# A change to a kernel

A Trainium2 kernel in Tile. Each change is traced through the code before it is run; then its result is given, and at the end why.

## The inputs

From the reference program:

~~~python
D_MODEL = 1024
BATCH = 1
SEQ = 1024
DEPTH = 2
HEAD_DIM = 64
ROT_DIM = HEAD_DIM // 4
ROPE_THETA = 500000.0
A_HEADS = (D_MODEL // 2) // (2 * HEAD_DIM)
B_HEADS = (D_MODEL // 2) // HEAD_DIM
KV_LORA = D_MODEL // 4
IDX_HEADS = 4
IDX_DIM = 64
TOPK_MAX = 256
QBLOCK = 128
C_WIDTH = D_MODEL // 2
CONV_W = 3
POOL_WINDOWS = (2, 4, 8, 16)
POOL_WIDTH = D_MODEL // 2
POOL_GROUP = POOL_WIDTH // len(POOL_WINDOWS)
MEM_LEN = 256
X_HEADS = 4
X_HEAD_DIM = D_MODEL // 8
D_FF = 4 * D_MODEL
EPS = 1e-6
N_EVEN = (DEPTH + 1) // 2
N_ODD = DEPTH // 2
EVEN_SPLITS = (A_HEADS * 2 * HEAD_DIM, A_HEADS * 2 * HEAD_DIM, A_HEADS * 2 * HEAD_DIM,
               B_HEADS * HEAD_DIM, KV_LORA, IDX_HEADS * IDX_DIM, IDX_DIM, IDX_HEADS)
EVEN_IN = sum(EVEN_SPLITS)
ODD_SPLITS = (C_WIDTH, C_WIDTH, C_WIDTH, POOL_WIDTH)
ODD_IN = sum(ODD_SPLITS)
kernel_name = 'hybrid_diff_dsa_conv_pool_trunk'
~~~

The reference program's inputs, by name, type and shape:

~~~text
x: float32 [1, 1024, 1024]
mem: float32 [1, 256, 1024]
positions: int32 [1, 1024]
g_mix: float32 [2, 1024]
g_xattn: float32 [2, 1024]
g_mem: float32 [2, 1024]
g_mlp: float32 [2, 1024]
wq_x: float32 [2, 1024, 512]
wkv_x: float32 [2, 1024, 1024]
gq_x: float32 [2, 128]
gk_x: float32 [2, 128]
wo_x: float32 [2, 512, 1024]
w_up: float32 [2, 1024, 4096]
w_down: float32 [2, 4096, 1024]
w_in_e: float32 [1, 1024, 2628]
gq_a: float32 [1, 64]
gk_a: float32 [1, 64]
lam_q1: float32 [1, 64]
lam_k1: float32 [1, 64]
lam_q2: float32 [1, 64]
lam_k2: float32 [1, 64]
g_sub_a: float32 [1, 128]
g_kv_b: float32 [1, 256]
w_kv_up_b: float32 [1, 256, 1024]
gq_b: float32 [1, 64]
gk_b: float32 [1, 64]
g_kidx: float32 [1, 64]
w_out_e: float32 [1, 1024, 1024]
w_in_o: float32 [1, 1024, 2048]
conv_w: float32 [1, 3, 512]
w_pool: float32 [1, 4, 128, 128]
pool_scale: float32 [1, 512]
w_out_o: float32 [1, 1024, 1024]
~~~

## The kernel

This version passes the check below. Parts that the changes do not touch are left out, as marked.

~~~python
from contextlib import ExitStack
import numpy as np
import concourse.bass as bass
import concourse.tile as tile
from concourse import mybir
from concourse.masks import make_identity
F32 = mybir.dt.float32
F32R = mybir.dt.float32r
BF = mybir.dt.bfloat16
I32 = mybir.dt.int32
AF = mybir.ActivationFunctionType
ALU = mybir.AluOpType
# ... lines 13 to 15 left out
P = 128
D = 1024
S = 1024
NC = D // P
NT = S // P
# ... lines 21 to 25 left out
NF = 16
GP = 4
# ... lines 28 to 44 left out
def body(tc, x, mem, positions, g_mix, g_xattn, g_mem, g_mlp, wq_x, wkv_x, gq_x, gk_x,
# ... lines 46 to 50 left out
    V = nc.vector
# ... lines 52 to 57 left out
    def pool(name, space=None, st=top, bufs=1, **kw):
        if space is not None:
            kw["space"] = space
        return st.enter_context(tc.tile_pool(name=name, bufs=bufs, **kw))
# ... lines 62 to 78 left out
    row = 0
# ... lines 80 to 94 left out
    def split(src, H, L, scale=None, E=None):
        if scale is None:
            act(H, src, AF.Copy)
            (E or V).tensor_sub(L, src, H.bitcast(F32))
        else:
            act(H, src, AF.Copy, scale=scale)
            V.scalar_tensor_tensor(L, src, scale, H.bitcast(F32), op0=ALU.mult, op1=ALU.subtract)
    def zero(o, like):
        V.tensor_scalar(o, like, BIG, 0.0, op0=ALU.is_gt, op1=ALU.mult)
    def mm3(ps, a, b, first, last, more=False):
        (aH, aL), (bH, bL) = a, b
        nc.tensor.matmul(ps, aH, bH, start=first, stop=False, skip_group_check=more)
        nc.tensor.matmul(ps, aH, bL, start=False, stop=False, skip_group_check=more)
        nc.tensor.matmul(ps, aL, bH, start=False, stop=last, skip_group_check=more)
    def newton(o, v, y, t, eps):
        V.scalar_tensor_tensor(t, v, eps, y, op0=ALU.add, op1=ALU.mult)
        V.scalar_tensor_tensor(t, t, -0.5, y, op0=ALU.mult, op1=ALU.mult)
        V.scalar_tensor_tensor(o, t, 1.5, y, op0=ALU.add, op1=ALU.mult)
# ... lines 113 to 118 left out
    xTd = dr.tile([NC, P, S], F32, name="xTd")
    qkvd = dr.tile([S, 8, 3, P], F32, name="qkvd")
    mkvd = dr.tile([2, 2, P, 1024], F32, name="mkvd")
    ud = dr.tile([2, NF, 7, P, 512], F32, name="ud")
    def mk_w(st, n):
        wp = pool("wp", st=st, reuse_waits="tile")
        def wraw(name):
            return wp.tile([P, 1024], F32, name=name, tag="wr", bufs=2)
        def wpair(name):
            return (wp.tile([P, 1024], F32R, name=name + "h", tag="wh", bufs=n),
                    wp.tile([P, 1024], F32R, name=name + "l", tag="wl", bufs=n))
        def wunit(src, a, b, name, E=None, HL=None):
            raw = wraw(name + "r")
            nc.sync.dma_start(raw[:, :a * b].rearrange("p (a b) -> p a b", a=a), src)
            if HL is None:
                HL = wpair(name)
            H, L = HL
            split(raw[:, :a * b], H[:, :a * b], L[:, :a * b], E=E)
            return (H[:, :a * b].rearrange("p (a b) -> p a b", a=a),
                    L[:, :a * b].rearrange("p (a b) -> p a b", a=a))
        return wunit, wraw, wpair
    def kcols(w, c0, n):
        return w.rearrange("(c p) n -> p c n", p=P)[:, :, c0:c0 + n]
# ... lines 142 to 156 left out
    p1 = ExitStack()
    lp = pool("p1", st=p1)
# ... lines 159 to 161 left out
    opp = pool("op1", st=p1)
    psp = pool("ps1", PSUM, st=p1)
    wunit, _, _ = mk_w(p1, 4)
    def mm(name):
        return psp.tile([P, 512], F32, name=name, tag="mm", bufs=8)
    def op(name):
        return opp.tile([P, HW_], F32R, name=name, tag="op", bufs=32)
    def tmp(name, dt=F32):
        return lp.tile([P, 512], dt, name=name, tag="tmp", bufs=4)
# ... lines 171 to 176 left out
    def widx_in(k0, k1):
        widx.append(wunit(kcols(w_in_e[0], 2304, 324)[:, k0:k1, :], k1 - k0, 324, "wi", V))
    pg = mm("pg")
# ... lines 180 to 193 left out
    xg = [[None] * NC for _ in range(2)]
    def prep_x(hf):
        for c in range(NC):
            ps = mm("xtp")
            for i in range(4):
                nc.tensor.transpose(ps[:, i * P:(i + 1) * P], xs[4 * hf + i][:, c * P:(c + 1) * P], ident)
            H, L = op("xgH"), op("xgL")
            split(ps, H, L, gc("g_mix", c))
            xg[hf][c] = (H, L)
            xc = tmp("xc")
# ... lines 204 to 208 left out
            yield 0.9
# ... lines 210 to 216 left out
    def idx_proj(hf, prep):
        ps = [mm("pidx") for _ in range(4)]
        for c in range(NC):
            next(prep)
            H, L = xg[hf][c]
            wH, wL = widx[c // 3]
            for i in range(4):
                sl = slice(i * P, (i + 1) * P)
                mm3(ps[i][:, :324], (H[:, sl], L[:, sl]), (wH[:, c % 3, :], wL[:, c % 3, :]), c == 0, c == NC - 1)
            yield 2.5
# ... lines 227 to 232 left out
    pg = mm("pg")
# ... lines 234 to 237 left out
    def rope(E, v, t0, nt, nh, tag):
# ... lines 239 to 243 left out
        if n > 64:
            ts_ = [tmp("rp")[:, :n] for i in range(4)]
# ... lines 246 to 271 left out
    V.tensor_scalar(nn, nn, MAGIC, None, op0=ALU.add)
    V.tensor_scalar(nn, nn, MAGIC, None, op0=ALU.subtract)
    for cc, src in ((c1, ang), (c2, rr), (c3, rr), (c4, rr)):
        V.scalar_tensor_tensor(rr, nn, -cc, src, op0=ALU.mult, op1=ALU.add)
    V.tensor_scalar(rr, rr, 0.5, None, op0=ALU.mult)
    r2 = lp.tile([P, NT, 8], F32, name="r2", tag="qky", bufs=4)
    V.tensor_mul(r2, rr, rr)
    def horner(o, cs):
        V.tensor_scalar(o, r2, cs[-1], cs[-2], op0=ALU.mult, op1=ALU.add)
        for cc in cs[-3::-1]:
            V.tensor_mul(o, o, r2)
            V.tensor_scalar(o, o, cc, None, op0=ALU.add)
# ... lines 284 to 289 left out
    V.scalar_tensor_tensor(sinT, nn, 2.0, rr, op0=ALU.mult, op1=ALU.mult)
    V.scalar_tensor_tensor(cosT, nn, -2.0, nn, op0=ALU.mult, op1=ALU.mult)
    V.tensor_scalar(cosT, cosT, 1.0, None, op0=ALU.add)
# ... lines 293 to 308 left out
    V.tensor_reduce(le[:, 0:1], l1, axis=AX.X, op=ALU.add)
    V.tensor_reduce(le[:, 1:2], l3, axis=AX.X, op=ALU.add)
    act(le, le, AF.Exp)
    V.tensor_sub(lam, le[:, 0:1], le[:, 1:2])
    V.tensor_scalar(lam, lam, LAM_INIT, -1.0, op0=ALU.add, op1=ALU.mult)
# ... lines 314 to 317 left out
    def idx_fin(hf):
        sl = slice(4 * hf, 4 * hf + 4)
        kiv = idxs[:, sl, 256:320]
        ksq = tmp("ksq")[:, :256].rearrange("p (a b) -> p a b", a=4)
        act(ksq, kiv, AF.Square)
        V.tensor_reduce(ki_ms[:, sl], ksq, axis=AX.X, op=ALU.add)
# ... lines 324 to 329 left out
    def kit(hf):
        ps = mm("kitp")
# ... lines 332 to 354 left out
    COL = {i: k for k, i in enumerate(DV + AC)}
    ND = len(DV)
    kact = sm("kact", [P, NS])
    def topk():
# ... lines 359 to 366 left out
        def q_tr(t):
            qs, qT = qTs[t]
            for j in range(2):
                ps = mm("qitp")
# ... lines 371 to 378 left out
        yield 10.
        kit(1)
        q_tr(2)
        yield 1.
        for t in range(2, NT):
# ... lines 384 to 386 left out
            for k0 in range(0, ext, 512):
# ... lines 388 to 390 left out
                dst = iview(t)[:, k0:k0 + kn]
                for h in range(4):
                    ps = mm("isc")
# ... lines 394 to 396 left out
                    rl = tmp("rl")
                    act(rl[:, :kn], ps[:, k0 - m0:k0 - m0 + kn], AF.Relu)
                    wi = idxs[:, t, 320 + h:321 + h]
                    if h == 0:
                        V.tensor_scalar(dst, rl[:, :kn], wi, None, op0=ALU.mult)
                    else:
                        V.scalar_tensor_tensor(dst, rl[:, :kn], wi, dst, op0=ALU.mult, op1=ALU.add)
# ... lines 404 to 408 left out
                    yield 0.6
# ... lines 410 to 413 left out
        yield 1.
        for i in range(NS):
            c = COL[i]
            V.tensor_scalar(jnk()[:, :EXT[i + 2]], iview(i + 2), 0.0, None, op0=ALU.is_ge, op1=ALU.add,
# ... lines 418 to 420 left out
            yield 1.
        V.tensor_scalar(sgn, cnt, float(TOPK), None, op0=ALU.is_lt)
        V.tensor_mul(krow, sgn, kext)
        V.tensor_scalar(krow, krow, float(TOPK), None, op0=ALU.add)
        V.tensor_scalar(sgn, sgn, -2.0, 1.0, op0=ALU.mult, op1=ALU.add)
        V.scalar_tensor_tensor(kact, krow, -2.0, kact, op0=ALU.mult, op1=ALU.add)
        for i in range(NS):
            c = COL[i]
            E = G if i % 2 else V
            E.tensor_scalar(iview(i + 2), iview(i + 2), sgn[:, c:c + 1], 1.0, op0=ALU.mult, op1=ALU.mult)
            yield 0.6
        for b in range(30, -1, -1):
# ... lines 433 to 438 left out
            for i in DV:
                c = COL[i]
                V.tensor_scalar(jnk()[:, :EXT[i + 2]], iview(i + 2), cf_[:, c:c + 1], None,
                                op0=ALU.is_ge, op1=ALU.add, accum_out=cnt[:, c:c + 1])
            yield 4.2
# ... lines 444 to 447 left out
        for i in AC:
# ... lines 449 to 453 left out
            V.tensor_tensor_reduce(far, far, iview(t), op0=ALU.add, op1=ALU.min, scale=1.0, scalar=BIG,
                                   accum_out=xthr[:, c:c + 1])
            yield 1.5
        V.tensor_copy(xthr[:, :ND], thr[:, :ND])
        V.tensor_mul(xthr, xthr, sgn)
        for i in range(NS):
# ... lines 460 to 463 left out
            E = G if i % 2 else V
            E.tensor_scalar(v, v, sgn[:, c:c + 1], 1.0, op0=ALU.mult, op1=ALU.mult)
            yield 0.6
        for i in range(NS):
# ... lines 468 to 474 left out
            V.tensor_scalar(gt, v, th, None, op0=ALU.is_gt, op1=ALU.add, accum_out=cnt[:, c:c + 1])
            V.tensor_scalar(eq, v, th, None, op0=ALU.is_equal)
            V.tensor_tensor_scan(v, eq, eq, 0.0, op0=ALU.add, op1=ALU.bypass)
            yield 1.5
            V.tensor_scalar(need[:, c:c + 1], cnt[:, c:c + 1], -1.0, float(TOPK), op0=ALU.mult, op1=ALU.add)
            V.scalar_tensor_tensor(eq, v, need[:, c:c + 1], eq, op0=ALU.is_le, op1=ALU.mult)
            V.scalar_tensor_tensor(gt, gt, -1.0, eq, op0=ALU.add, op1=ALU.add)
            yield 1.5
            act(bias[:, EOFF[t]:EOFF[t] + ext], gt, AF.Copy, scale=-NEG)
            yield 0.5
        tap("bias", bias)
    def w_in(c0, name):
        return lambda E: [wunit(kcols(w_in_e[0], c0, 256)[:, 4 * i:4 * i + 4, :], 4, 256, name, E) for i in range(2)]
    def proj(w, name, evac):
        for t in range(NT):
            hf, i = divmod(t, 4)
            sl = slice(i * P, (i + 1) * P)
            ps = mm(name)[:, :256]
            for c in range(NC):
                H, L = xg[hf][c]
                wH, wL = w[c // 4]
                mm3(ps, (H[:, sl], L[:, sl]), (wH[:, c % 4, :], wL[:, c % 4, :]), c == 0, c == NC - 1)
            evac(ps, t)
            yield 2.6
# ... lines 499 to 501 left out
    def qk_block(mmf, g, j, tabs, h0, scl):
        def run(w):
            ms = lp.tile([P, NT, 4], F32, name="msq", tag="msq", bufs=2)
            def evac(ps, t):
                pv = ps.rearrange("p (h e) -> p h e", h=4)
                sq = lp.tile([P, 4, 64], F32, name="sq", tag="sq", bufs=2)
                act(sq, pv, AF.Square, scale=scl[:, t:t + 1])
                y = lp.tile([P, 4, 64], F32, name="qky", tag="qky", bufs=4)
                V.tensor_mul(y, pv, g[:, None, :].to_broadcast([P, 4, 64]))
                V.tensor_reduce(ms[:, t, :], sq, axis=AX.X, op=ALU.add)
                rope(G, y[:, None, :, :], t, 1, 4, "q")
                nc.sync.dma_start(qkvd[t * P:(t + 1) * P, h0 // 2:h0 // 2 + 2, j, :],
                                    y.rearrange("p (a b) e -> p a (b e)", a=2))
            yield from mmf(w, evac)
            rsqrt(mf, ms, my, mt, 1.0 / 64)
            for tab, k in tabs:
                V.scalar_tensor_tensor(tab[:, :, h0:h0 + 4], mf, k, scl[:, :, None].to_broadcast([P, NT, 4]),
                                       op0=ALU.mult, op1=ALU.mult)
        return run
    def v_block(mmf, u0, scl):
        def run(w):
            def evac(ps, t):
                y = lp.tile([P, 256], F32, name="vy", tag="qky", bufs=4)
                act(y, ps, AF.Copy, scale=scl[:, t:t + 1])
                nc.sync.dma_start(qkvd[t * P:(t + 1) * P, u0:u0 + 2, 2, :],
                                    y.rearrange("p (a b) -> p a b", a=2))
            yield from mmf(w, evac)
        return run
# ... lines 530 to 534 left out
    def ck_block(w):
        ckT.extend([(aux(f"ckH{i}", F32R), aux(f"ckL{i}", F32R)) for i in range(2)])
        todo = []
        def ck_tr():
            t, ck = todo.pop(0)
            ps2 = mm("cktp")
            for j in range(2):
                nc.tensor.transpose(ps2[:, j * P:(j + 1) * P], ck[:, j * P:(j + 1) * P], ident)
            for j in range(2):
                split(ps2[:, j * P:(j + 1) * P], ckT[j][0][:, t * P:(t + 1) * P],
# ... lines 545 to 553 left out
        yield from proj(w, "pck", evac)
# ... lines 555 to 559 left out
    def kv_load():
        for j in range(2):
            H, L = aux("kvH", F32R), aux("kvL", F32R)
            wunit(w_kv_up_b[0, j * P:(j + 1) * P, :].rearrange("p (a n) -> p a n", a=1), 1, D, "kv", G, (H, L))
            kvw.append((H, L))
    def kvproj(c0):
        def f(_, evac):
            for t in range(NT):
                sl = slice(t * P, (t + 1) * P)
                ps = mm("pkv")[:, :256]
                for j in range(2):
                    mm3(ps, (ckT[j][0][:, sl], ckT[j][1][:, sl]), tuple(z[:, c0:c0 + 256] for z in kvw[j]),
                        j == 0, j == 1)
                evac(ps, t)
                yield 0.65
# ... lines 575 to 586 left out
    def mem_tr(l):
        mo = mos[l]
        big = [(aux("mH", F32R), aux("mL", F32R)) for _ in range(2)]
        for c in range(0, NC, 2):
            ps = mm("memtp")
# ... lines 592 to 595 left out
            H, L = big[c // 4]
            for d_ in range(2):
                s_ = slice(256 * d_, 256 * d_ + 256)
                o_ = slice(256 * ((c + d_) % 4), 256 * ((c + d_) % 4) + 256)
                split(ps[:, s_], H[:, o_], L[:, o_], gc("g_mem", l * NC + c + d_))
                mo.append((H[:, o_], L[:, o_]))
    def w_mk(l, h):
        return lambda E: wunit(kcols(wkv_x[l], h * P, P), NC, P, "wk", E)
    def w_mv(l, n):
        return lambda E: [wunit(kcols(wkv_x[l], 512 + n * 256, 256)[:, 4 * i:4 * i + 4, :], 4, 256, "wv", E)
# ... lines 606 to 609 left out
    def mk_block(l, h):
        def run(w):
            if h == 0 and l == 0:
                mem_tr(0)
            mo = mos[l]
            ps = mm("mk")[:, :256]
            for c in range(NC):
                mm3(ps, (w[0][:, c, :], w[1][:, c, :]), mo[c], c == 0, c == NC - 1)
            kk = lp.tile([P, 256], F32, name="mkk", tag="qky", bufs=4)
            sq = lp.tile([P, 256], F32, name="mks", tag="qky", bufs=4)
            act(kk, ps, AF.Copy)
            act(sq, ps, AF.Square)
            def tail():
                pm = mm("mkm")[:, :256]
                nc.tensor.matmul(pm, ones_h, sq, start=True, stop=True)
                y = tmp("mky")[:, :256]
                t2 = tmp("mkt")[:, :256]
                rsqrt(sq, pm, y, t2)
                V.scalar_tensor_tensor(kk, kk, gkq[:, l:l + 1], sq, op0=ALU.mult, op1=ALU.mult)
                nc.sync.dma_start(mkvd[l, 0, :, h * 256:(h + 1) * 256], kk)
            while mtail:
                mtail.pop(0)()
            mtail.append(tail)
            yield 2.6
        return run
    def mv_block(l, n):
        def run(w):
            if n == 1 and l == 0:
                mem_tr(1)
            mo = mos[l]
            for i in range(2):
                ps = mm("mv")[:, :256]
                for c in range(NC):
                    H, L = mo[c]
                    sl = slice(i * P, (i + 1) * P)
                    mm3(ps, (H[:, sl], L[:, sl]), (w[c // 4][0][:, c % 4, :], w[c // 4][1][:, c % 4, :]),
                        c == 0, c == NC - 1)
                vv = tmp("mvv")[:, :256]
                while mtail:
                    mtail.pop(0)()
                act(vv, ps, AF.Copy)
                nc.sync.dma_start(mkvd[l, 1, :, i * 512 + n * 256:i * 512 + (n + 1) * 256], vv)
                yield 2.6
        return run
# ... lines 654 to 670 left out
    def all_blocks():
# ... lines 672 to 674 left out
        for b in range(len(blocks)):
            first.append(("b", b))
            for t in range(NT):
                order.append(("b", b))
                if 1 <= b < 5 and t in (1, 3, 6):
                    m = next(mi)
# ... lines 681 to 685 left out
        w, gens = {}, {}
        def ask():
            nonlocal room
            while first and size[first[0]] <= room:
                k = first.pop(0)
# ... lines 691 to 693 left out
        for k in order:
            if k not in gens:
                gens[k] = (blocks if k[0] == "b" else mems)[k[1]][1](w[k])
            v = next(gens[k])
            left[k] -= 1
            if not left[k]:
                drain(gens[k])
# ... lines 701 to 704 left out
            if k == ("b", 8) and left[k] < 4:
                load(lambda: aux("tok0")[:, :768].rearrange("p (t j e) -> p t j e", t=2, j=3))
            if k[0] == "b" and k[1] >= 7:
                weave(iter((v,)), kv, 1.4)
            yield v
    toks = []
    pairs_ = iter([(u, pr) for u in range(8) for pr in range(4)])
    def load(mk):
        u, pr = next(pairs_, (None, None))
        if u is not None:
            tk = mk()
            nc.sync.dma_start(tk.rearrange("p t j e -> p t (j e)"),
                              qkvd[pr * 256:(pr + 1) * 256, u].rearrange("(t p) j e -> p t (j e)", p=P))
            toks.append(tk)
    def all_kv():
        for run in kvs:
            yield from run(None)
# ... lines 722 to 727 left out
    next(ab)
# ... lines 729 to 736 left out
    p1.close()
    class Stage:
        def __init__(self, gain, row, late=False):
            self.gain, self.row, self.late = gain, row, late
            self.xg = [[None] * NC for _ in range(2)]
            self.rb = [None, None]
            self.acc = [None, None]
        def operand(self, hf, c):
            H, L = op("xgH"), op("xgL")
            split(xT[c][:, hs[hf]], H, L, gc(self.gain, self.row * NC + c))
            self.xg[hf][c] = (H, L)
        def chunk(self, hf, c):
            src = xT[c][:, hs[hf]]
            if not (self.late and hf):
# ... lines 751 to 754 left out
            else:
                sq = tmp("sq")
                act(sq, src, AF.Square)
                G.tensor_add(self.acc[hf], self.acc[hf], sq)
        def fin(self, hf):
            if self.rb[hf] is None:
                ps = mm("ms")
                nc.tensor.matmul(ps, ones_d, self.acc[hf], start=True, stop=True)
                rb = here[1].tile([P, HW_], F32, name="rb", tag="rb", bufs=2)
                y, t2 = tmp("rby"), tmp("rbt")
                rsqrt(rb, ps, y, t2)
                self.rb[hf] = rb
            return self.rb[hf]
        def cols(self, hf):
            if self.rb[hf] is None:
                ps = mm("msc")
# ... lines 771 to 773 left out
                rb, rb2, y, t2 = [lp3.tile([P, 4], F32, name=nm, tag=nm, bufs=2) for nm in ("rbc", "rbc2", "qy", "qt")]
                V.tensor_copy(rb2, ps[:, :4])
                rsqrt(rb, rb2, y, t2)
# ... lines 777 to 779 left out
    def out_proj(wsrc, opnd, K, nxt, ncol, E=None):
        per = ncol // P
        ws = {}
        def wl(n):
            g = n // per
            if g not in ws:
                kk = 1024 // ncol
                ws[g] = [wunit(kcols(wsrc, g * ncol, ncol)[:, i * kk:(i + 1) * kk, :], min(K, kk), ncol, "wo", E)
                         for i in range((K + kk - 1) // kk)]
            kk = 1024 // ncol
            return lambda k: tuple(z[:, k % kk, (n % per) * P:(n % per + 1) * P] for z in ws[g][k // kk])
        def half(hf):
            for n in range(NC):
                if NC // per > 4 and hf and n == 0:
                    ws.clear()
                w = wl(n)
                ps = mm("op")
                for k in range(K):
                    mm3(ps, w(k), opnd[hf][k], k == 0, k == K - 1)
                V.tensor_add(xT[n][:, hs[hf]], xT[n][:, hs[hf]], ps)
                nxt.chunk(hf, n)
                yield 0.64 * K
        half.load = wl
        return half
    mixo = [[None] * NC for _ in range(2)]
    s1 = Stage("g_xattn", 0, True)
    wout = out_proj(w_out_e[0], mixo, NC, s1, P)
    p2 = ExitStack()
    up = pool("p2", st=p2, reuse_waits="tile", side="right")
    p2a = ExitStack()
    ua = pool("p2a", st=p2a, reuse_waits="tile")
    psp2 = pool("ps2", PSUM, st=p2, reuse_waits="tile")
    def pm2(name):
        return psp2.tile([P, 512], F32, name=name, tag="mm", bufs=4)
# ... lines 814 to 816 left out
    gsub = up.tile([P, 1], F32, name="gsub")
    eps_1 = up.tile([P, P], F32, name="eps_1")
# ... lines 819 to 821 left out
    def prep(u, E=G):
        U = units[u] = {}
        U["kq"] = [ua.tile([P, 2, S], F32R, name=nm, tag=f"{nm}{u % 2}") for nm in ("kqH", "kqL")]
        U["v"] = up.tile([P, NT, 2, P], F32R, name="v", tag=f"v{u % 2}")
        vH, vL = [U["v"][:, :, i, :] if u < 4 else U["v"][:, :, :, 64 * i:64 * i + 64] for i in range(2)]
        for pr in range(4):
            tk = toks.pop(0)
            load(lambda: ua.tile([P, 2, 3, P], F32, name="tok", tag="tok", bufs=3))
# ... lines 830 to 835 left out
            yield
# ... lines 837 to 840 left out
            split(ps.rearrange("p (j n) -> p j n", j=2), *[z[:, :, 256 * pr:256 * pr + 256] for z in U["kq"]])
            yield
    steps = [(u, t) for u in range(8) for t in (range(NT) if u < 7 else (6, 7, 4, 5, 2, 3, 0, 1))]
    st_ = {}
    def scores(i):
        u, t = steps[i]
        ext = EXT[t]
        T = st_[i] = dict(p=[])
        for nm in ("mx", "nb", "su"):
            T[nm] = up.tile([P, 2], F32, name=nm, tag=nm, bufs=4)
        kq = units[u]["kq"]
        T["p"] = [up.tile([P, 1024], F32, name="p", tag="p", bufs=9) for c in range(2)]
        mx2 = up.tile([P, 2], F32, name="mx2", tag="mx2", bufs=2) if ext > 512 else None
        for k0 in range(0, ext, 512):
# ... lines 855 to 857 left out
            for n, (a, b) in enumerate(((0, 0), (0, 1), (1, 0))):
# ... lines 859 to 864 left out
            for c in range(2):
                V.tensor_tensor_reduce(T["p"][c][:, k0:k0 + kn], ps[:, c, :kn], mask, op0=ALU.add, op1=ALU.max,
# ... lines 867 to 870 left out
    def exps(i):
        u, t = steps[i]
# ... lines 873 to 877 left out
    def norms(i):
        u, t = steps[i]
# ... lines 880 to 882 left out
        if u < 4:
            dg = DG.setdefault((u, t // 2), None) if t % 2 else up.tile([P, 2, P], F32, name="dg", tag="dg", bufs=3)
# ... lines 885 to 891 left out
        else:
            V.reciprocal(ri, ri)
            for c, p_ in enumerate(T["p"]):
# ... lines 895 to 897 left out
    def combine(i):
        u, t = steps[i]
        T, ext = st_[i], EXT[t]
        if u < 4 and t not in COMB:
            p0, p1_ = T["p"]
            V.scalar_tensor_tensor(p0[:, :ext], p1_[:, :ext], T["su"][:, 1:2], p0[:, :ext],
                                   op0=ALU.mult, op1=ALU.add)
    PT = {}
    PB = {4: 12, 2: 4}
    def groups(i):
        u, t = steps[i]
        return [(h, k0) for h in range(1 if u < 4 else 2) for k0 in range(0, t + 1, 4)]
    def transp(i, h, k0):
        u, t = steps[i]
# ... lines 912 to 914 left out
        if key not in PT:
            kp = min(4, 2 * j + 2 - k0)
            PT[key] = tuple(up.tile([P, kp, 256], F32R, name=nm, tag=f"PT{kp}", bufs=PB[kp]) for nm in ("PH", "PL"))
# ... lines 918 to 921 left out
        ps = pm2("ptp")
# ... lines 923 to 926 left out
        split(sv, PT[key][0][:, :kn, qsl], PT[key][1][:, :kn, qsl])
    def values(i):
        u, t = steps[i]
# ... lines 930 to 936 left out
        dst = mix[u][:, j * 256:(j + 1) * 256]
        if isA:
            for k in range(kn):
                pH, pL = PT[(u, j, 0, k // 4 * 4)]
                mm3(po[:, :256], (v[:, k, 0, :], v[:, k, 1, :]), (pH[:, k % 4, :], pL[:, k % 4, :]),
                    k == 0, k == kn - 1)
            act(dst, po[:, :256], AF.Copy)
        else:
            for h in range(2):
                hs_ = slice(256 * h, 256 * h + 256)
                for k in range(kn):
                    for n, z in enumerate(PT[(u, j, h, k // 4 * 4)]):
# ... lines 949 to 951 left out
                act(dst[here, :], po[here, hs_], AF.Copy)
                V.tensor_add(dst[here, :], dst[here, :], po[there, hs_])
        if isA:
            scr = up.tile([P, 3, 256], F32, name="scr", tag="scr", bufs=2)
            sq, y, t2 = scr[:, 0, :], scr[:, 1, :], scr[:, 2, :]
            G.tensor_mul(sq, dst, dst)
            def fin():
                pn = pm2("an")[:, :256]
                nc.tensor.matmul(pn, ones_h, sq, start=True, stop=False)
                dg = DG.pop((u, j))
# ... lines 962 to 965 left out
                V.tensor_mul(t2, pn, y)
                G.tensor_mul(t2, t2, y)
                G.tensor_scalar(t2, t2, -0.5, 1.5, op0=ALU.mult, op1=ALU.add)
                G.tensor_mul(sq, t2, y)
                V.scalar_tensor_tensor(dst, dst, gsub, sq, op0=ALU.mult, op1=ALU.mult)
# ... lines 971 to 975 left out
    NSTEP = len(steps)
    for i in range(NSTEP + 4):
        if i < NSTEP and i % NT == 0:
            u = steps[i][0]
# ... lines 980 to 982 left out
        if i == NSTEP:
            p2a.close()
            wunit, wraw, wpair = mk_w(top, 4)
            wout.load(0)
            wout.load(1)
# ... lines 988 to 995 left out
        if 0 <= i - 3 < NSTEP and steps[i - 3][1] % 2:
# ... lines 997 to 1001 left out
        next(pg_, None)
        if fins and fins[0][0] <= i - 2:
            fins.pop(0)[1]()
        for h, k0 in gs[nh_:]:
            transp(i - 2, h, k0)
    while fins:
        fins.pop(0)[1]()
    for u in range(8):
        tap(f"mix{u}", mix[u][:, :1024])
    p2.close()
# ... lines 1012 to 1017 left out
    def stage_pool(name, ntmp=6):
        if here[0] is not None:
            here[0].close()
        here[0] = ExitStack()
        here[1] = pool(name, st=here[0], reuse_waits="tile")
        here[2] = ntmp
        return here[1]
    stage_pool("mixout")
    def mm(name):
        return psp3.tile([P, 512], F32, name=name, tag="mm", bufs=8)
    def op(name):
        return opp3.tile([P, HW_], F32R, name=name, tag="op", bufs=40)
    def opf(name):
        return opp3.tile([P, HW_], F32, name=name, tag="op", bufs=40)
    def tmp(name, dt=F32):
        return here[1].tile([P, 512], dt, name=name, tag="tmp", bufs=here[2])
    hs = [slice(0, HW_), slice(HW_, S)]
    xT = [xp.tile([P, S], F32, name=f"xT{c}") for c in range(NC)]
    def x_load(hf, c):
        nc.sync.dma_start(xT[c][:, hs[hf]], xTd[c, :, hs[hf]])
    def mix_split(hf, c):
        H, L = op("mxH"), op("mxL")
        split(mix[c][:, hs[hf]], H, L, E=G if c % 2 else V)
        mixo[hf][c] = (H, L)
    for c in range(NC):
        mix_split(0, c)
        x_load(0, c)
        if c == 3:
            wout.load(2)
    for c, _ in enumerate(wout(0)):
# ... lines 1048 to 1050 left out
    for c in range(NC):
        tap(f"xa{c}", xT[c])
    def cross(l, s, nxt):
        stage_pool(f"cross{l}")
        scale = float(P) ** -0.5
        wq = [wunit(kcols(wq_x[l], h * P, P), NC, P, "wq") for h in range(4)]
        mkv = [[(op("mkvH"), op("mkvL")) for _ in range(2)] for _ in range(2)]
        o = [[None] * 4 for _ in range(2)]
        U = [dict() for _ in range(8)]
        def queries(k, c0, c1):
            hf, h = divmod(k, 4)
            u = U[k]
            if c0 == 0:
                u["ps"] = mm("q")
            for c in range(c0, c1):
                mm3(u["ps"], (wq[h][0][:, c, :], wq[h][1][:, c, :]), s.xg[hf][c], c == 0, c == NC - 1)
            if c1 == NC:
                HL = aux("qHL", F32R)
                u["q"] = (HL[:, :512], HL[:, 512:1024])
                split(u["ps"], *u["q"])
                u["sq"] = tmp("qsq")
                act(u["sq"], u["ps"], AF.Square)
        def norm(k):
            hf = k // 4
            u = U[k]
            rb, rb2 = s.cols(hf)
            pn = mm("qn")
            for t in range(4):
                nc.tensor.matmul(pn[:, t:t + 1], u["sq"][:, t * P:(t + 1) * P], ones_h[:, 0:1], start=True, stop=True)
            f, ms, y, t2 = [lp3.tile([P, 4], F32, name=nm, tag=nm, bufs=2) for nm in ("qf", "qm", "qy", "qt")]
            V.tensor_mul(ms, pn[:, :4], rb2)
            rsqrt(f, ms, y, t2)
            V.scalar_tensor_tensor(f, f, scale, rb, op0=ALU.mult, op1=ALU.mult)
            u["f"] = f
        def scores(k):
            hf, h = divmod(k, 4)
            u = U[k]
            mx = lp3.tile([P, 4], F32, name="xmx", tag="xmx", bufs=2)
            su = lp3.tile([P, 4], F32, name="xsu", tag="xsu", bufs=2)
            kk = tuple(z[:, (h % 2) * 256:(h % 2) * 256 + 256] for z in mkv[0][h // 2])
            pss = []
            for tp in range(2):
                ps = mm("xlg")
                for i in range(2):
                    tsl = slice((2 * tp + i) * P, (2 * tp + i + 1) * P)
                    mm3(ps[:, i * 256:(i + 1) * 256], tuple(z[:, tsl] for z in u["q"]), kk, True, True)
                V.tensor_reduce(mx[:, 2 * tp:2 * tp + 2], ps.rearrange("p (t k) -> p t k", t=2), axis=AX.X, op=ALU.max)
                pss.append(ps)
            u["sm"] = mx, su, pss
        def soft(k):
            u = U[k]
# ... lines 1102 to 1116 left out
        def transp(k):
            u = U[k]
            u["PT"] = []
            for j in range(2):
                ps = mm("xtp")
# ... lines 1122 to 1124 left out
                HL = (op("PH"), op("PL"))
                split(ps, *HL)
                u["PT"].append(HL)
        def values(k):
            hf, h = divmod(k, 4)
            ps = mm("xo")
            for j in range(2):
                mm3(ps, tuple(z[:, h * P:(h + 1) * P] for z in mkv[1][j]), U[k]["PT"][j], j == 0, j == 1)
            if hf:
                o[hf][h] = (op("oH"), op("oL"))
            else:
                HL = aux("oHL", F32R)
                o[hf][h] = (HL[:, :512], HL[:, 512:1024])
            split(ps, *o[hf][h])
        wo = out_proj(wo_x[l], o, 4, nxt, 256)
        W = wo(0)
        late = {1: (0,), 2: (1,), 3: (2, 3, 4)}
        for k in range(12):
            if k < 8:
                queries(k, 0, 3)
            else:
                next(W, None)
# ... lines 1147 to 1149 left out
            for c in late.get(k, ()):
# ... lines 1151 to 1153 left out
            if k < 8:
                queries(k, 3, NC)
            else:
                next(W, None)
            if k == 3:
                for c in range(5, NC):
# ... lines 1160 to 1164 left out
            if k in (0, 1):
                raw = wraw("mkvr")
                nc.sync.dma_start(raw, mkvd[l, k])
                for j in range(2):
                    split(raw[:, j * 512:(j + 1) * 512], *mkv[k][j])
        drain(W)
        first = nxt.first_half()
        for _ in wo(1):
            next(first, None)
        drain(first)
    def pairs(ngroup, first, wsrc, nxt, last=None):
        pend = first(0)
        for g in range(ngroup):
            ops = pend
            rows = wsrc[2 * g * P:2 * (g + 1) * P, :].rearrange("(i p) n -> p i n", p=P)
            w = [wunit(rows[:, :, i * HW_:(i + 1) * HW_], 2, HW_, "wd") for i in range(2)]
            pend = first(g + 1) if g + 1 < ngroup else None
            tail = []
            if g == ngroup - 1:
                if last is not None:
                    last()
                todo = [(hf, n0 + n) for n0 in (0, 4) for hf in range(2) for n in range(4)]
            else:
                todo = [(hf, n) for n in range(NC) for hf in range(2)]
            for hf, n in todo:
                ps = mm("dn")
                for k in range(2):
                    mm3(ps, tuple(z[:, k, (n % 4) * P:(n % 4 + 1) * P] for z in w[n // 4]), ops[k][hf], k == 0, k == 1)
                V.tensor_add(xT[n][:, hs[hf]], xT[n][:, hs[hf]], ps)
                if g == ngroup - 1:
                    tail.append((hf, n))
                    if len(tail) > 1:
                        nxt(*tail.pop(0))
# ... lines 1198 to 1208 stand in the diff
                self.acc[hf] = lp3.tile([P, HW_], F32, name="acc", tag="acc", bufs=2)
                act(self.acc[hf], src, AF.Square)
            else:
                sq = tmp("sq")
                act(sq, src, AF.Square)
                G.tensor_add(self.acc[hf], self.acc[hf], sq)
        def rms(self, hf):
            ps = mm("ms")
            nc.tensor.matmul(ps, ones_d, self.acc[hf], start=True, stop=True)
            rb, y, t2 = tmp("rb"), tmp("rby"), tmp("rbt")
            rsqrt(rb, ps, y, t2)
            return rb
# ... lines 1221 to 1226 stand in the diff
            for j, nm in enumerate(("B11", "B21")):
                for i in range(4):
                    z = self.raw[i][j] = opf("hf")
                    self.norm(z, 0, 4 * j + i, rb)
# ... lines 1231 to 1236 stand in the diff
            self.B[nm][i] = (op("hH"), op("hL"))
# ... lines 1238 to 1246 stand in the diff
            yield
            for i in range(4):
                b22[i] = opf("hf")
                self.norm(b22[i], 1, 4 + i, rb)
                V.tensor_sub(t[i], b22[i], t[i])
                self.operand("T2", i, t[i])
                V.tensor_sub(t[i], self.raw[i][1], t[i])
            yield
            for i in range(4):
                self.operand("B22", i, b22[i])
            yield
            for i in range(4):
                V.tensor_sub(b12[i], b22[i], b12[i])
                self.operand("T3", i, b12[i])
            yield
# ... lines 1262 to 1299 stand in the diff
            split(f2, *u2)
            half = lambda u, k: tuple(z[:, k * 512:(k + 1) * 512] for z in u)
            W[p] = dict(S1=h1, S2=half(u1, 0), S4=half(u1, 1), S3=half(u2, 0), A22=half(u2, 1))
        def p1(p):
            X[p] = mm("up")
            prod(X[p], tuple(z[:, :512] for z in A1[p]), "B11", True)
            C[p] = [tmp("c11")]
            act(C[p][0], X[p], AF.Copy)
        def p2(p):
            y = mm("up")
            prod(y, tuple(z[:, 512:] for z in A1.pop(p)), "B21", True)
            c = C[p][0]
# ... lines 1312 to 1317 stand in the diff
            c22 = tmp("c22")
            act(c22, wb, AF.Copy)
            prod(x, w["S2"], "T2", False)
            c12 = tmp("c12")
            act(c12, x, AF.Copy)
# ... lines 1323 to 1328 stand in the diff
            if then is not None:
                p1(then)
            prod(x, w["A22"], "T4", False)
            c21 = tmp("c21")
            act(c21, x, AF.Relu)
# ... lines 1334 to 1374 stand in the diff
        def operands(g, n):
            U[g, n] = []
            for k in range(GP):
                z = tmp("ur")
                nc.sync.dma_start(z, ud[l, g * GP + k, n])
                if n in (0, 5):
                    HL = aux("uHL", F32R)
                    HL = (HL[:, :512], HL[:, 512:])
                else:
                    HL = (op("uH"), op("uL"))
                split(z, *HL)
                U[g, n].append(HL)
        def weights(g, q):
            def raw(z, i, m):
# ... lines 1389 to 1406 stand in the diff
            yield unit(s)
            yield unit(a11)
            G.tensor_sub(s, a12, a11)
            yield unit(s)
            yield unit(a21)
            yield unit(a12)
            yield unit(a22)
        steps = [(g, q, n) for g in range(NG) for q in range(2) for n in range(7)]
        gens, ready = {}, {}
        def prepare(i):
            if i >= len(steps):
                return
# ... lines 1419 to 1459 stand in the diff
    s3 = Stage("g_mix", 1)
    mlp(0, s2, s3.chunk)
    for c in range(NC):
        tap(f"xc{c}", xT[c])
    rec = cp.tile([P, 16], F32, name="rec")
    G.iota(rec, pattern=[[1, 16]], base=1, channel_multiplier=0, allow_small_or_imprecise_dtypes=True)
    V.reciprocal(rec, rec)
    oddp = stage_pool("odd")
    pads = [oddp.tile([P, 1040], F32, name=f"pad{i}") for i in range(3)]
    wpl = wunit(w_pool[0].rearrange("g c d -> c g d"), 4, P, "wpl", None,
                [op("wplH"), op("wplL")])
    def lin_chunk(c0, name, evac):
        w = wunit(kcols(w_in_o[0], c0, P), NC, P, name)
        for hf in range(2):
            ps = mm(name)
            for c in range(NC):
                mm3(ps, (w[0][:, c, :], w[1][:, c, :]), s3.xg[hf][c], c == 0, c == NC - 1)
            evac(hf, ps)
    def conv_chunk(j):
# ... lines 1479 to 1483 left out
        def e2(hf, ps):
            sl = u[:, 16 + hf * 512:528 + hf * 512]
            h_ = tmp("hc")
# ... lines 1487 to 1491 left out
        def e3(hf, ps):
            b = 16 + hf * 512
            g_ = tmp("gb")
            V.tensor_mul(g_, ps, s3.fin(hf))
            cv = tmp("cv")
            act(cv, u[:, b:b + 512], AF.Copy, scale=gc("conv_w", 8 + j))
            V.scalar_tensor_tensor(cv, u[:, b - 1:b + 511], gc("conv_w", 4 + j), cv, op0=ALU.mult, op1=ALU.add)
            V.scalar_tensor_tensor(cv, u[:, b - 2:b + 510], gc("conv_w", j), cv, op0=ALU.mult, op1=ALU.add)
            G.tensor_mul(cv, cv, g_)
            HL = aux("cHL", F32R)
            split(cv, HL[:, :512], HL[:, 512:1024])
            res[hf] = (HL[:, :512], HL[:, 512:1024])
        lin_chunk(j * P, "gb", e3)
        return res
    def pool_chunk(g):
# ... lines 1507 to 1512 left out
        while ptail:
            ptail.pop()()
# ... lines 1515 to 1529 left out
        for hf in range(2):
            HL = aux("pHL", F32R)
            split(cur[:, 16 + hf * 512:528 + hf * 512], HL[:, :512], HL[:, 512:1024])
            pHL.append(HL)
        def tail():
            for hf, HL in enumerate(pHL):
                ps = mm("pool")
                mm3(ps, (wpl[0][:, g, :], wpl[1][:, g, :]), (HL[:, :512], HL[:, 512:1024]), True, True)
                HL2 = aux("dHL", F32R)
                split(ps, HL2[:, :512], HL2[:, 512:1024], gc("pool_scale", g))
                res[hf] = (HL2[:, :512], HL2[:, 512:1024])
        ptail.append(tail)
        return res
    ptail = []
    def odd_first(g):
        r_ = []
        for i in range(2):
            j = (2 * g + i) % 4
            r_.append(conv_chunk(j) if g < 2 else pool_chunk(j))
        return r_
    s4 = Stage("g_xattn", 1, True)
# ... lines 1551 to 1557 stand in the diff
    def finish(hf, c):
        ps = mm("fin")
        for i in range(4):
            nc.tensor.transpose(ps[:, i * P:(i + 1) * P], xT[c][:, hf * 512 + i * P:hf * 512 + (i + 1) * P], ident)
        o_ = tmp("fo")
        act(o_, ps, AF.Copy)
        nc.sync.dma_start(out[0, hf * 512:(hf + 1) * 512, c * P:(c + 1) * P].rearrange("(t p) d -> p t d", p=P),
                          o_.rearrange("p (t d) -> p t d", t=4))
    mlp(1, s5, finish)
    here[0].close()
    top.close()
_INS = ['x', 'mem', 'positions', 'g_mix', 'g_xattn', 'g_mem', 'g_mlp', 'wq_x', 'wkv_x', 'gq_x', 'gk_x',
        'wo_x', 'w_up', 'w_down', 'w_in_e', 'gq_a', 'gk_a', 'lam_q1', 'lam_k1', 'lam_q2', 'lam_k2',
        'g_sub_a', 'g_kv_b', 'w_kv_up_b', 'gq_b', 'gk_b', 'g_kidx', 'w_out_e', 'w_in_o', 'conv_w',
        'w_pool', 'pool_scale', 'w_out_o']
# ... lines 1573 to 1579 stand in the diff
        arrays[f"in_{name}_dram"] = a
        args.append(nc.dram_tensor(f"in_{name}_dram", a.shape, mybir.dt.from_np(a.dtype), kind="ExternalInput").ap())
    args.append(nc.dram_tensor("out_0_dram", (1, S, D), F32, kind="ExternalOutput").ap())
    with tile.TileContext(nc, schedule_with_timeline_sim=True) as tc:
        body(tc, *args)
    r = _run(nc, [arrays], core_ids=[0])
    return r.results[0]["out_0_dram"]
~~~

## The check

Each version is built for the chip and then run in the instruction-level simulator with its race detector on. The run must end, and the outputs must be finite and agree with the reference within bounds. A version can fail by a data race, a semaphore race, a deadlock, NaN or inf, wrong values, a read of memory that it has not written, or a refusal by the build. The simulator fills memory that was never written with NaN and refuses most reads of bytes that still belong to an earlier tile. Tile gives a tile its slot at its first write; tiles of one tag take their slots in the order in which the code first writes them, while other ready work may be reordered; a deadlock over slots is found when the kernel is built. The race detector takes semaphore waits and drains, with what follows from them, as order. Queue order serves between TensorE's matmuls and transposes, except in the row-tile case below; on another engine it does not order a compute instruction's write after an earlier compute instruction's read, whatever the distance. It also counts as data races, when nothing orders them, two engines on one PSUM bank and 32-partition quadrant, reads included; two matmuls from different row tiles of one tiling mode into one bank and quadrant; and two Pool instructions in which different Q7 cores both read or both write the same 16 partitions, the cores being counted from each operand's start partition. A wait on an engine's compute instruction covers its earlier compute instructions. Most reads of SBUF or PSUM bytes last written under another tensor's name are refused, padding included.

## Change 1, to the kernel above

~~~diff
--- before.py
+++ after.py
@@ -1198,11 +1198,12 @@
             while tail:
                 nxt(*tail.pop(0))
     class Halves:
-        def __init__(self, gain, row):
-            self.gain, self.row = gain, row
+        def __init__(self, gain, row, l):
+            self.gain, self.row, self.l = gain, row, l
             self.acc = [None, None]
             self.B = {nm: [None] * 4 for nm in ("B11", "B21", "B22", "T1", "T2", "T3", "T4")}
             self.raw = [[None, None] for _ in range(4)]
+            self.A1 = {}
         def chunk(self, hf, c):
             src = xT[c][:, hs[hf]]
             if c == 0:
@@ -1221,6 +1222,12 @@
         def norm(self, o, hf, c, rb):
             V.scalar_tensor_tensor(o, xT[c][:, hs[hf]], gc(self.gain, self.row * NC + c), rb, op0=ALU.mult,
                                    op1=ALU.mult)
+        def load(self, dst, f):
+            nc.sync.dma_start(dst.rearrange("p (a b) -> p a b", a=NC), kcols(w_up[self.l], f * P, P))
+        def early(self, p, raw):
+            self.load(raw, 2 * p)
+            self.A1[p] = wpair("wu")
+            split(raw, *self.A1[p])
         def first_half(self):
             rb = self.rms(0)
             yield
@@ -1231,6 +1238,8 @@
                     HL = aux("hHL", F32R)
                     self.B[nm][i] = (HL[:, :512], HL[:, 512:])
                     split(z, *self.B[nm][i])
+                    if i == 3:
+                        self.early(j, wraw("wur"))
                     if i % 2:
                         yield
         def operand(self, nm, i, z):
@@ -1238,9 +1247,10 @@
             split(z, *self.B[nm][i])
         def second_half(self):
             rb = self.rms(1)
+            yield
             b12, b22, t = [None] * 4, [None] * 4, [None] * 4
             for i in range(4):
-                b12[i], t[i] = opf("hf"), tmp("ht")
+                b12[i], t[i] = opf("hf"), (opf if i < 3 else tmp)("ht")
                 self.norm(b12[i], 1, i, rb)
                 V.tensor_sub(t[i], b12[i], self.raw[i][0])
                 self.operand("T1", i, t[i])
@@ -1262,38 +1272,28 @@
             for i in range(4):
                 self.operand("T4", i, t[i])
             yield
-    def up_half(l, s):
-        pu = stage_pool(f"up{l}", 12)
-        B = s.B
+    def up_half(l, s, wx, down):
+        B, A1 = s.B, s.A1
+        W = {}
+        X, C = {}, {}
         def prod(ps, w, nm, first):
             for i in range(4):
                 mm3(ps, tuple(z[:, i * P:(i + 1) * P] for z in w), B[nm][i], first and i == 0, i == 3, not first)
-        def load(dst, f):
-            nc.sync.dma_start(dst.rearrange("p (a b) -> p a b", a=NC), kcols(w_up[l], f * P, P))
         def square(z, src):
             V.scalar_tensor_tensor(z, src, 0.0, src, op0=ALU.max, op1=ALU.mult)
-        A1 = {}
-        W = {}
-        X, C = {}, {}
-        def early(p):
-            raw = pu.tile([P, 1024], F32, name="wur", tag="wr1", bufs=1)
-            load(raw, 2 * p)
-            HL = wpair("wu")
-            split(raw, *HL)
-            A1[p] = HL
         def late(p):
             f1, f2 = wraw("wur"), wraw("wur")
-            load(f2, 2 * p + 1)
-            load(f1, 2 * p)
+            s.load(f2, 2 * p + 1)
+            s.load(f1, 2 * p)
             a11, a12 = f1[:, :512], f1[:, 512:]
             a21, a22 = f2[:, :512], f2[:, 512:]
             s1 = tmp("s1")
             G.tensor_add(s1, a21, a22)
+            h1 = tuple(z[:, :512] for z in wpair("wu"))
+            split(s1, *h1)
             G.tensor_sub(a21, a11, a21)
             G.tensor_sub(a11, s1, a11)
             G.tensor_sub(a12, a12, a11)
-            h1 = (tmp("s1h", F32R), tmp("s1l", F32R))
-            split(s1, *h1)
             u1 = wpair("wu")
             split(f1, *u1)
             u2 = wpair("wu")
@@ -1312,6 +1312,8 @@
             V.tensor_add(c, c, y)
             square(c, c)
         def rest(p, then):
+            def store(n, z):
+                nc.sync.dma_start(ud[l, p, n], z)
             w, x, c11 = W.pop(p), X.pop(p), C[p][0]
             wb = mm("up")
             prod(wb, w["S1"], "T1", True)
@@ -1323,6 +1325,10 @@
             prod(wb, w["S4"], "B22", False)
             V.tensor_add(c12, c12, wb)
             square(c12, c12)
+            store(0, c12)
+            t1 = tmp("t1")
+            V.tensor_sub(t1, c11, c12)
+            store(1, t1)
             prod(x, w["S3"], "T3", False)
             V.tensor_add(c22, c22, x)
             square(c22, c22)
@@ -1334,41 +1340,43 @@
             act(c21, c21, AF.Square)
             if then is not None:
                 p2(then)
-            t1, t2, t4 = tmp("t1"), tmp("t2"), tmp("t4")
-            V.tensor_sub(t1, c11, c12)
+            t2, t4 = tmp("t2"), tmp("t4")
             V.tensor_sub(t2, c21, t1)
+            store(2, t2)
+            store(3, c21)
             V.tensor_sub(c11, c21, c11)
+            store(4, c11)
             V.tensor_sub(t4, c22, t2)
-            for n, z in enumerate((c12, t1, t2, c21, c11, c22, t4)):
-                nc.sync.dma_start(ud[l, p, n], z)
-        K0, K1 = 4, 2
+            store(5, c22)
+            store(6, t4)
+        K0, K1 = 4, 1
         sec = s.second_half()
-        early(0)
-        early(1)
-        for p in range(K0):
-            p1(p)
-            if p:
-                p2(p - 1)
-            if p + 2 < K0:
-                early(p + 2)
-            if p == 0:
-                next(sec)
-            if p == 1:
-                late(0)
-            if p == 2:
-                next(sec)
-        p2(K0 - 1)
+        s.early(2, wx("wur"))
+        p1(0)
+        next(sec)
+        s.early(3, wx("wur"))
+        p1(1)
+        p2(0)
+        next(sec)
+        late(0)
+        p1(2)
+        p2(1)
+        next(sec)
+        p1(3)
+        p2(2)
+        p2(3)
         drain(sec)
         for p in range(NF):
             q = p + K1
-            if q >= K0 and q < NF:
-                early(q)
+            if p + 2 >= K0 and p + 2 < NF:
+                s.early(p + 2, wx("wur"))
+            if p == NF - 1:
+                down(0)
             rest(p, q if K0 <= q < NF else None)
             if p + 1 < NF:
                 late(p + 1)
     ORDER = (("A11", 0), ("S1", 1), ("S2", 2), ("S4", 3), ("S3", 4), ("A12", 5), ("A22", 6))
-    def down_half(l, nxt):
-        pd = stage_pool(f"down{l}", 8)
+    def down_half(l, nxt, wx):
         wv = w_down[l].rearrange("(k i p) n -> p i k n", i=2, p=P)
         NG = NF // GP
         U = {}
@@ -1389,18 +1397,16 @@
                 c0 = m * 512 + q * 256
                 nc.sync.dma_start(z.rearrange("p (k n) -> p k n", k=GP), wv[:, i, g * GP:(g + 1) * GP, c0:c0 + 256])
                 return z
-            def own(name):
-                return pd.tile([P, 1024], F32, name=name, tag=name, bufs=1)
             def unit(z):
                 u = wpair("wd")
                 split(z, *u)
                 return u
-            a11 = raw(own("wdr0"), 0, 0)
+            a11 = raw(wx("wdr"), 0, 0)
             yield unit(a11)
             a21 = raw(wraw("wdr"), 0, 1)
             a22 = raw(wraw("wdr"), 1, 1)
-            a12 = raw(own("wdr1"), 1, 0)
-            s = own("wdr2")
+            a12 = raw(wx("wdr"), 1, 0)
+            s = wx("wdr")
             G.tensor_add(s, a21, a22)
             G.tensor_sub(a21, a11, a21)
             G.tensor_sub(a11, s, a11)
@@ -1419,41 +1425,47 @@
             g, q, n = steps[i]
             if n == 0:
                 gens[g, q] = weights(g, q)
+            ready[i] = next(gens[g, q])
             if q == 0:
                 operands(g, n)
-            ready[i] = next(gens[g, q])
         def add(m, hf, ps):
             V.tensor_add(xT[m][:, hs[hf]], xT[m][:, hs[hf]], ps)
+        def run():
+            bank = {}
+            for i, (g, q, n) in enumerate(steps):
+                if i:
+                    prepare(i + AHEAD)
+                w = ready.pop(i)
+                for j in range(2):
+                    b = (0, 1, 0, 1, 0, 2, 0)[n]
+                    new = n in (0, 1, 5)
+                    if new:
+                        bank[j, b] = mm("dn")
+                    ps = bank[j, b]
+                    for k in range(GP):
+                        mm3(ps, tuple(z[:, k * 256 + j * P:k * 256 + j * P + P] for z in w), U[g, n][k],
+                            new and k == 0, k == GP - 1, not new)
+                for j in range(2):
+                    m = 2 * q + j
+                    ps = bank[j, (0, 1, 0, 1, 0, 2, 0)[n]]
+                    add(*((m, 1), (m + 4, 0), (m, 0), (m, 0), (m + 4, 0), (m, 1), (m + 4, 1))[n], ps)
+                if g == NG - 1:
+                    done = {4: ((0, 0), (0, 4)), 6: ((1, 0), (1, 4))}.get(n, ())
+                    for hf, m in done:
+                        for j in range(2):
+                            nxt(hf, m + 2 * q + j)
         AHEAD = 3
-        for i in range(AHEAD):
+        return prepare, run
+    def mlp(l, s, nxt):
+        pw = stage_pool(f"mlp{l}", 10)
+        def wx(name):
+            return pw.tile([P, 1024], F32, name=name, tag="wx", bufs=3)
+        prepare, run = down_half(l, nxt, wx)
+        up_half(l, s, wx, prepare)
+        for i in range(1, 4):
             prepare(i)
-        bank = {}
-        for i, (g, q, n) in enumerate(steps):
-            prepare(i + AHEAD)
-            w = ready.pop(i)
-            for j in range(2):
-                m = 2 * q + j
-                b = (0, 1, 0, 1, 0, 2, 0)[n]
-                new = n in (0, 1, 5)
-                if new:
-                    bank[j, b] = mm("dn")
-                ps = bank[j, b]
-                for k in range(GP):
-                    mm3(ps, tuple(z[:, k * 256 + j * P:k * 256 + j * P + P] for z in w), U[g, n][k],
-                        new and k == 0, k == GP - 1, not new)
-            for j in range(2):
-                m = 2 * q + j
-                ps = bank[j, (0, 1, 0, 1, 0, 2, 0)[n]]
-                add(*((m, 1), (m + 4, 0), (m, 0), (m, 0), (m + 4, 0), (m, 1), (m + 4, 1))[n], ps)
-            if g == NG - 1:
-                done = {4: ((0, 0), (0, 4)), 6: ((1, 0), (1, 4))}.get(n, ())
-                for hf, m in done:
-                    for j in range(2):
-                        nxt(hf, m + 2 * q + j)
-    def mlp(l, s, nxt):
-        up_half(l, s)
-        down_half(l, nxt)
-    s2 = Halves("g_mlp", 0)
+        run()
+    s2 = Halves("g_mlp", 0, 0)
     cross(0, s1, s2)
     for c in range(NC):
         tap(f"xb{c}", xT[c])
@@ -1551,7 +1563,7 @@
     pairs(4, odd_first, w_out_o[0], s4.chunk, lambda: ptail.pop()())
     for c in range(NC):
         tap(f"xd{c}", xT[c])
-    s5 = Halves("g_mlp", 1)
+    s5 = Halves("g_mlp", 1, 1)
     cross(1, s4, s5)
     for c in range(NC):
         tap(f"xe{c}", xT[c])
@@ -1573,7 +1585,7 @@
 def kernel(**inputs):
     import concourse.bacc as _bacc
     from concourse.bass_utils import run_bass_kernel_spmd as _run
-    nc = _bacc.Bacc("TRN2", target_bir_lowering=False, num_devices=1, dynamic_dma_scratch_size=4096)
+    nc = _bacc.Bacc("TRN2", target_bir_lowering=False, num_devices=1, dynamic_dma_scratch_size=1024)
     arrays, args = {}, []
     for name in _INS:
         a = np.ascontiguousarray(inputs[name])
~~~

### Trace

1. Hunks in order.
- `Halves.__init__`: new `l` and dict `A1`.
- New methods `load`, `early`: a DMA from `w_up` into a raw tile, then a split into one pair of tags wh/wl (4 slots each).
- `first_half`: calls `early(0)` and `early(1)` with `wraw` (tag wr, 2 slots), while `cross` still runs.
- `second_half`: one more `yield`; `t[0..2]` move from tag tmp to tag op (40 slots).
- `up_half`: no own pool; `h1` moves from tmp to a `wpair`; prologue rewritten; `K1` 2 to 1; `down(0)` before the last `rest`.
- `rest`: stores to `ud` spread out; `t1` computed earlier.
- `down_half`: own raw tiles become tag wx (3 slots); `prepare` takes weights before operands; the loop becomes `run`.
- `mlp`: one stage pool, tmp 10, wx 3. DMA scratch 4096 to 1024.

2. New names. The new lines of `Halves` use `wpair`, `wraw` and `kcols`, all locals of `body` bound before `cross` runs (`wunit, wraw, wpair = mk_w(top, 4)`). `kcols(w_up[self.l], f * P, P)` has shape [128, 8, 128], and `dst.rearrange(... a=NC)` on [P,1024] gives the same. `Halves("g_mlp", 0, 0)` and `(…, 1, 1)` supply `l`. The removed `pu`, `pd`, `own` and local `load` have no printed user left. `AHEAD` is set before `return prepare, run`, and only `run` reads it.

3. Does `early(0)` deadlock on wh/wl inside `cross`? `out_proj(wo_x[l], o, 4, nxt, 256)` has per = 2 and kk = 4, so one pair for each of four groups: all 4 slots, retained through `wo(1)` because `NC // per > 4` is false. In `for _ in wo(1): next(first, None)`, n=0 resumes to the `rms` yield, n=1 gives B11 i=0,1, and n=2 gives i=2,3 and `early(0)`. Group 0 had its last read at n=1, so its slot comes free. At n=4 `early(1)` follows the last read of group 1 at n=3. No release depends on the new pair.

4. wh/wl through the prologue. `early(2)` and `early(3)` take the slots of groups 2 and 3; A1[0..3] fill all four. `p2(0)` pops A1[0]. Then `late(0)` wants three pairs: h1 takes that slot; u1 waits for A1[1], u2 for A1[2]. Those are freed by `p2(1)` and `p2(2)`, later in the code. Do these need u1? `p1(2)`, `p2(1)`, `p1(3)`, `p2(2)` read A1, B11, B21 and write PSUM and tmp; none first-writes a wh/wl tile. Other ready work may pass the blocked split, so there is no cycle. The f1/f2 raw tiles stay held in wr meanwhile, but `early(2)` and `early(3)` use wx, so they do not queue behind them.

5. The main loop. p=0: `rest(0, None)`, then `late(1)` with 3 pairs. p=2: `early(4)` makes 3+1 = 4. p=3: A1[4] and W[3] fill four; `early(5)` waits for one of W[3]'s pairs, of which h1 is read first, by `prod(wb, w["S1"], "T1", True)`, which needs nothing of A1[5]. `rest(3, 4)` runs p1(4) and p2(4), freeing A1[4], then `late(4)`: 3 + A1[5] = 4. Last: p=13 makes A1[15], p=14 consumes it, and p=15 has q=16 so `then` is None. Each A1[q], q = 4..15, is made at p = q-2 and used at p = q-1. All are defined before use.

6. Are all right-hand operands ready? T1..T4 and B22 come from `sec`. The three `next(sec)` calls cover rms, T1 and T2; `drain(sec)` covers B22, T3 and T4 before `rest(0)`. The extra yield is counted.

7. Tag op, 40 slots, with three `t` added. At entry there are 8 raws. After T1: 8 + 4 b12 + 3 t + 8 = 23; raw[.][0] freed, 19. After T2: +4 b22 +8, raw[.][1] freed, 27. B22 pairs: 35. T3: each trip adds 2, then frees b12[i] and b22[i]; peak 37, end 35. T4: 37, 36; 38, 37; 39, 38; then 40 at i=3. It fits exactly, which the `i < 3` condition secures: by i=3 all three op tiles `t` have been split.

8. Tag tmp, 10 slots. In the prologue four c11, rb, ht and the short-lived rby, rbt, s1 stay within ten. In `rest(0)`: c11 of 0..3, c22, c12, t1, c21, t2, t4 is ten, with c12 free after `store(0)` and `t1`. At p=3 it is eight. No wait is circular.

9. Is the earlier `V.tensor_sub(t1, c11, c12)` right in value? c11 is final after `p2(p)`: for 0..3 in the prologue (`p2(2)`, `p2(3)` included), later in `rest(p-1)`. c12 is squared just before. `c11` is overwritten only after `t1`. Store indices 0..6 carry c12, t1, t2, c21, c11, c22, t4, the removed tuple's order, and no stored tile is altered after its store except by tracked reuse.

10. `late`: `split(s1, *h1)` now comes before the `G` subtractions. It only reads s1, and `G.tensor_sub(a11, s1, a11)` also reads it. `prod` slices 128-column pieces of the written first 512 columns of h1, so no unwritten bytes are read.

11. `down(0)` at p=15. It takes wx and one pair: W[15] holds three, A1[15] is gone, so one is free. `operands(0, 0)` reads `ud[l, 0..3, 0]`, stored at p=0..3. Its aux tiles need room: hHL (B11, B21) had its last readers in p1(15) and p2(15) within `rest(14)`, so eight are releasable. Operands n=1..3, in op, come only after `rest(15)`. `range(1, 4)` with `if i: prepare(i + AHEAD)` prepares 0..3, then 4 at i=1: none missed, none twice. The `prepare` swap changes no reader.

12. wx in `weights`: a11, a12, s are three live tiles in three slots; the next (g,q)'s a11 waits only for the previous a11, last read by the previous weights' own yields. No cycle.

13. Space. The MLP's stage pools were 12·2 + 4 = 28 KiB (up) and 16 + 12 = 28 (down); now 20 + 12 = 32 KiB. Scratch gives back 3 KiB, so net growth is about 1 KiB. The aux and constant sizes are left out, so the total cannot be formed. Printed DMAs issue from `nc.sync`; the Trainium skill ties the descriptor rings in SBUF to GpSimd-issued DMAs, so the small scratch matters little to them.

14. Races. New engine accesses go through pool tiles and `ud`, a Tile DRAM tile, so waits are generated. PSUM tiles of `mm` are whole banks; at most four X plus y and wb are live, under eight.

15. Weighing. No fault is found. The riskiest access is T4's last op pair at a count of exactly 40, closed by `(opf if i < 3 else tmp)("ht")`; next is the 1 KiB net space growth, which the scratch cut appears sized for. Forecast: the version will pass; the remaining risk is a build refusal for space.

Verdict before the run: it passes the check (chance of passing: 82 in 100).

### Result

The version passed the check. It also gave the right result on a Trainium2 chip.

## Why change 1 passed

A near version deadlocked:

~~~text
DeadlockException: Deadlock detected!
Tile wur_12809 (needed by I-12810, InstDMACopy from kernel.py::1226) is waiting for a slot of tag 'wx' of pool 'mlp0' (bufs=3); all of that tag's slots are held by wur_12410, wur_12523, wur_12666.
Tile wur_12390 (needed by I-12391, InstDMACopy from kernel.py::1226) is waiting for a slot of tag 'wr' of pool 'wp' (bufs=2); all of that tag's slots are held by wur_12282, wur_12283.
[cut]
~~~

From that version to this one:

~~~diff
--- before.py
+++ after.py
@@ -1251,5 +1251,5 @@
             b12, b22, t = [None] * 4, [None] * 4, [None] * 4
             for i in range(4):
-                b12[i], t[i] = opf("hf"), opf("ht")
+                b12[i], t[i] = opf("hf"), (opf if i < 3 else tmp)("ht")
                 self.norm(b12[i], 1, i, rb)
                 V.tensor_sub(t[i], b12[i], self.raw[i][0])
~~~

The tightest place is tag `op`, 40 slots. `B22`, `T1`, `T2`, `T3` and `T4` each need four pairs, and 5 × 8 = 40 fills the tag; `B11` and `B21` lie in `aux`. They stay live through the `rest` loop. With three `t` tiles in `op`, the count before `T4` is 32 + 3 = 35. The first three `T4` trips each add two and free one; the last adds two and frees none of this tag, so it ends at exactly 40. The line is `(opf if i < 3 else tmp)("ht")`.

With `opf("ht")` for all four, 36 stand before `T4`. The last trip needs H, L and `t[3]`: 39 + 2 = 41. L cannot get a slot until `t[3]` is released, and the subtraction that writes L is what still reads `t[3]`.

The visible message shows the consequence, likely so: without that `T4` pair `prod(x, w["A22"], "T4", False)` in `rest(0, None)` cannot finish, so `c21` is not written and the pair that holds `S3` and `A22` stays held. The `s1` of the next `late`, a later tile of tag `tmp`, waits behind `c21`, and the pairs split after it wait too. Then `late` raws fill `wr` (wur_12282, wur_12283), and `early` raws fill `wx` (wur_12410, wur_12523, wur_12666). The message is cut and shows no `op` line. The rule that a tile waits for a slot of its tag comes from the message; the count comes from the code.

The trace in hindsight. The forecast was right. Step 7 decided it: the recount gives the same 35, then 37, 36, 38, 37, 39, 38 and 40, and step 15 named the line that the near version lacks.

One number in step 7 is false: "peak 37" for T3. The last reader of `b22[i]` is `V.tensor_sub(b12[i], b22[i], b12[i])`, ahead of the pair, so the need is 35 − 1 + 2 = 36. The end value of 35 stands.

Step 13 rested on left-out sizes; the pass settles that the space suffices. The pass also settles the doubts over slots of wh/wl, wx and tmp in steps 3 to 5, 8, 11 and 12.

To carry over. When a change moves temporaries into a tag that also holds long-lived operand pairs, count the slots at the last pair, with its source tile still live until the second half of the split has read it.
